# A change to a kernel

A Trainium2 kernel in Tile. Each change is traced through the code before it is run; then its result is given, and at the end why.

## The inputs

From the reference program:

~~~python
D_MODEL = 2048
BATCH = 1
SEQ = 256
DEPTH = 1
S5_WIDTH = D_MODEL // 4
S5_GROUP = 16
S5_GROUPS = S5_WIDTH // S5_GROUP
S5_STATE = 64
LRU_WIDTH = 3 * D_MODEL // 4
LRU_HEADS = 12
LRU_HEAD_DIM = LRU_WIDTH // LRU_HEADS
CONV_WIDTH = 4
LRU_C = 8.0
IN_COLS = S5_WIDTH + 2 * LRU_WIDTH + 2 * D_MODEL
MOE_GROUPS = 4
EXPERTS_PER_GROUP = 8
N_EXPERTS = MOE_GROUPS * EXPERTS_PER_GROUP
TOP_K = 2
EXPERT_FF = D_MODEL // 8
NORM_EPS = 1e-6
kernel_name = 'hybrid_s5_rglru_hmoe_block'
~~~

The reference program's inputs, by name, type and shape:

~~~text
x: float32 [1, 256, 2048]
norm_mix_w: float32 [1, 2048]
w_in: float32 [1, 2048, 7680]
b_gate: float32 [1, 4096]
s5_lam_re: float32 [1, 32, 64]
s5_lam_im: float32 [1, 32, 64]
s5_log_step: float32 [1, 32]
s5_b_re: float32 [1, 32, 64, 16]
s5_b_im: float32 [1, 32, 64, 16]
s5_c_re: float32 [1, 32, 16, 64]
s5_c_im: float32 [1, 32, 16, 64]
s5_d: float32 [1, 512]
s5_w_glu: float32 [1, 512, 512]
s5_b_glu: float32 [1, 512]
lru_conv_w: float32 [1, 4, 1536]
lru_conv_b: float32 [1, 1536]
lru_w_a: float32 [1, 12, 128, 128]
lru_b_a: float32 [1, 1536]
lru_w_x: float32 [1, 12, 128, 128]
lru_b_x: float32 [1, 1536]
lru_lambda: float32 [1, 1536]
w_proj_s5: float32 [1, 512, 2048]
w_proj_lru: float32 [1, 1536, 2048]
w_out: float32 [1, 2048, 2048]
norm_ffn_w: float32 [1, 2048]
w_router_group: float32 [1, 2048, 4]
b_router_group: float32 [1, 4]
w_router_expert: float32 [1, 2048, 32]
b_router_expert: float32 [1, 32]
w_e_gate: float32 [1, 32, 2048, 256]
w_e_up: float32 [1, 32, 2048, 256]
w_e_down: float32 [1, 32, 256, 2048]
norm_final_w: float32 [2048]
~~~

## The kernel

This version passes the check below. Parts that the changes do not touch are left out, as marked.

~~~python
import math
from contextlib import ExitStack
import concourse.bass as bass
import concourse.tile as tile
from concourse import mybir
from concourse.masks import make_identity
from concourse._compat import with_exitstack
F32 = mybir.dt.float32
F32R = mybir.dt.float32r
BF16 = mybir.dt.bfloat16
I32 = mybir.dt.int32
AF = mybir.ActivationFunctionType
ALU = mybir.AluOpType
AX = mybir.AxisListType
PSUM = bass.MemoryType.PSUM
DRAM = bass.MemoryType.DRAM
P = 128
T = 256
D = 2048
KD = 16
HEADS = 12
EPS = 1e-6
MAGIC = 12582912.0
LN2_HI = 0.693359375
LN2_LO = -2.12194440e-4
TWO_PI = (6.28125, 0.0019350051879882812, 2.0 * math.pi - 6.28125 - 0.0019350051879882812)
# ... lines 27 to 47 left out
):
    nc = tc.nc
    V, A, G, PE = nc.vector, nc.scalar, nc.gpsimd, nc.tensor
    AHEAD = 4000
    const = ctx.enter_context(tc.tile_pool(name="const", bufs=1))
    units = ctx.enter_context(tc.tile_pool(name="units", bufs=1))
    psum = ctx.enter_context(tc.tile_pool(name="psum", bufs=1, space=PSUM))
    dram = ctx.enter_context(tc.tile_pool(name="dram", bufs=1, space=DRAM))
    x1_d = dram.tile([T, D], F32, name="x1_d")
    uid = [0]
    def nm(s):
        uid[0] += 1
        return f"{s}_{uid[0]}"
    def acc_bank():
        return psum.tile([P, 512], F32, tag="acc", bufs=4, name=nm("acc"))
    def mid_bank():
        return psum.tile([P, 512], F32, tag="mid", bufs=2, name=nm("mid"))
    def aux_bank():
        return psum.tile([P, 512], F32, tag="aux", bufs=2, name=nm("aux"))
    ident = const.tile([P, P], F32, name="ident")
    make_identity(nc, ident)
    prm = const.tile([P, C_END], F32, name="prm")
    mhalf = const.tile([P, 2], F32, name="mhalf")
    V.memset(mhalf, -0.5)
    def col(c, i=0):
        return prm[:, c + i:c + i + 1]
    def split(src, n, pool=units, eng=V):
        hi = pool.tile([P, 1024], F32R, tag="whi", bufs=4, name=nm("whi"))
        lo = pool.tile([P, 1024], F32R, tag="wlo", bufs=4, name=nm("wlo"))
        with tc.high_priority(AHEAD):
            A.activation(hi[:, :n], src, AF.Copy)
            eng.tensor_tensor(lo[:, :n], src, hi[:, :n].bitcast(F32), op=ALU.subtract)
        return hi, lo
    def mm3(ps, whi, wlo, ahi, alo, first, last):
        PE.matmul(ps, whi, ahi, start=first, stop=False)
        PE.matmul(ps, whi, alo, start=False, stop=False)
        PE.matmul(ps, wlo, ahi, start=False, stop=last)
    def mm3w(ps, ahi, alo, whi, wlo, first, last):
        PE.matmul(ps, ahi, whi, start=first, stop=False)
        PE.matmul(ps, alo, whi, start=False, stop=False)
        PE.matmul(ps, ahi, wlo, start=False, stop=last)
    def rsqrt_small(pool, v, n, tag, between=None):
        r = pool.tile([P, n], F32, tag=tag, name=nm(tag))
        t = pool.tile([P, n], F32, tag=tag + "t", name=nm(tag))
        G.tensor_tensor(r, v, mhalf[:, :n], op=ALU.pow)
        if between is not None:
            between()
        V.tensor_tensor(t, r, r, op=ALU.mult)
        V.tensor_tensor(t, t, v, op=ALU.mult)
        V.tensor_scalar(t, t, -0.5, 1.5, op0=ALU.mult, op1=ALU.add)
        V.tensor_tensor(r, r, t, op=ALU.mult)
        return r
    mraw = ctx.enter_context(tc.tile_pool(name="mraw", bufs=1, reuse_waits="tile"))
    left = ExitStack()
    right = ExitStack()
    brp = left.enter_context(tc.tile_pool(name="brp", bufs=1, reuse_waits="tile"))
    hp = right.enter_context(tc.tile_pool(name="hp", bufs=1, side="right", reuse_waits="tile"))
    tb_ = right.enter_context(tc.tile_pool(name="tb_", bufs=1, side="right", reuse_waits="tile"))
    br_hi = brp.tile([P, KD, T], F32R, name="br_hi")
    br_lo = brp.tile([P, KD, T], F32R, name="br_lo")
    hT_hi = hp.tile([P, KD, T], F32R, name="hT_hi")
    hT_lo = hp.tile([P, KD, T], F32R, name="hT_lo")
    part = hp.tile([P, KD, T], F32, name="part")
    last_dma = [None]
    def load_unit(src, n):
        raw = mraw.tile([P, 2048], F32, tag="raw", bufs=3, name=nm("raw"))
        with tc.high_priority(AHEAD):
            last_dma[0] = nc.sync.dma_start(raw[:, :n], src).ins
        return raw
    rb = tb_.tile([P, T], F32, name="rb")
    with tc.tile_pool(name="xp", bufs=1, side="right", reuse_waits="tile") as xp:
        ones = xp.tile([P, P], F32, name="ones")
        V.memset(ones, 1.0)
        xt = xp.tile([P, KD, T], F32, name="xt")
        nc.gpsimd.dma_start(prm, prm_d)
        ssp = aux_bank()[:, :T]
        first_raw = mraw.tile([P, 2048], F32, tag="raw", bufs=3, name="raw_first")
# ... lines 125 to 133 left out
        for k4 in range(4):
            ks = slice(4 * k4, 4 * k4 + 4)
            sq = xp.tile([P, 4, T], F32, tag="sq", bufs=2, name=nm("sq"))
# ... lines 137 to 139 left out
        vv = xp.tile([P, T], F32, name="vv")
        t_ = xp.tile([P, T], F32, name="t_")
# ... lines 142 to 144 left out
        V.tensor_tensor(t_, rb, rb, op=ALU.mult)
        V.tensor_tensor(t_, t_, vv, op=ALU.mult)
        V.tensor_scalar(t_, t_, -0.5, 1.5, op0=ALU.mult, op1=ALU.add)
        V.tensor_tensor(rb, rb, t_, op=ALU.mult)
        for k in range(KD):
            xs = xp.tile([P, T], F32, tag="xs", bufs=2, name=nm("xs"))
# ... lines 151 to 155 left out
    wk = wks.enter_context(tc.tile_pool(name="wk", bufs=1, side="right", reuse_waits="tile"))
    half_b = tb_.tile([P, C_LAM - C_BGATE], F32, name="half_b")
    V.tensor_scalar(half_b, prm[:, C_BGATE:C_LAM], 0.5, None, op0=ALU.mult)
    def hcol(c, i=0):
        c = c - C_BGATE
        return half_b[:, c + i:c + i + 1]
    def exp_parts(z, n, tag):
        t = lambda s, dt=F32: wk.tile([P, n], dt, name=nm(tag + s))
        zc, kf, r, q = t("zc"), t("kf"), t("r"), t("q")
        V.tensor_scalar(zc, z, 88.0, -87.0, op0=ALU.min, op1=ALU.max)
        V.tensor_scalar(kf, zc, math.log2(math.e), MAGIC, op0=ALU.mult, op1=ALU.add)
        V.tensor_scalar(kf, kf, MAGIC, None, op0=ALU.subtract)
# ... lines 168 to 173 left out
        V.tensor_scalar(ei, kf, 127.0, None, op0=ALU.add)
        V.tensor_scalar(eo, ei, 23, None, op0=ALU.logical_shift_left)
        return eo.bitcast(F32), q
    zin = wk.tile([P, 28], F32, name="zin")
# ... lines 178 to 181 left out
    ex = wk.tile([P, 28], F32, name="ex")
    V.scalar_tensor_tensor(ex, q0, 1.0, E0, op0=ALU.add, op1=ALU.mult)
    step = ex[:, 0:16]
    ey = ex[:, 16:28]
    lw = wk.tile([P, 12], F32, name="lw")
    lw2 = wk.tile([P, 12], F32, name="lw2")
    sp = wk.tile([P, 12], F32, name="sp")
    V.tensor_scalar(lw, ey, 2.0, None, op0=ALU.add)
    V.reciprocal(lw, lw)
    V.tensor_tensor(lw, lw, ey, op=ALU.mult)
    V.tensor_tensor(lw2, lw, lw, op=ALU.mult)
# ... lines 193 to 195 left out
    V.scalar_tensor_tensor(sp, sp, 2.0, lw, op0=ALU.add, op1=ALU.mult)
    nl = wk.tile([P, 12], F32, name="nl")
    V.tensor_scalar(nl, prm[:, C_LAM:C_LAM + 12], -1.0, 0.0, op0=ALU.mult, op1=ALU.max)
    V.tensor_tensor(sp, sp, nl, op=ALU.add)
    sp2 = tb_.tile([P, 12], F32, name="sp2")
    sp4n = tb_.tile([P, 12], F32, name="sp4n")
    V.tensor_scalar(sp2, sp, 2.0, None, op0=ALU.mult)
    V.tensor_scalar(sp4n, sp, -4.0, None, op0=ALU.mult)
    t16 = lambda s: wk.tile([P, 16], F32, name=nm(s))
    lre, lim = prm[:, C_LRE:C_LRE + 16], prm[:, C_LIM:C_LIM + 16]
    zr, th = t16("zr"), t16("th")
    V.tensor_tensor(zr, lre, step, op=ALU.mult)
    V.tensor_tensor(th, lim, step, op=ALU.mult)
    E1, q1 = exp_parts(zr, 16, "e1")
    rho, rm1 = tb_.tile([P, 16], F32, name="rho"), t16("rm1")
    V.scalar_tensor_tensor(rho, q1, 1.0, E1, op0=ALU.add, op1=ALU.mult)
    V.tensor_tensor(rm1, q1, E1, op=ALU.mult)
# ... lines 213 to 215 left out
    V.tensor_scalar(kt, kt, MAGIC, None, op0=ALU.subtract)
# ... lines 217 to 219 left out
    V.tensor_scalar(hx, hx, 0.5, None, op0=ALU.mult)
    V.tensor_tensor(y2, hx, hx, op=ALU.mult)
# ... lines 222 to 227 left out
    V.scalar_tensor_tensor(sn, sn, 1.0, hx, op0=ALU.add, op1=ALU.mult)
    V.tensor_scalar(cs, cs, 1.0, None, op0=ALU.add)
    omc, nre, nim, den = t16("omc"), t16("nre"), t16("nim"), t16("den")
    cre, cim, ta, tb = t16("cre"), t16("cim"), t16("ta"), t16("tb")
    LOC = 17
    loc_c = tb_.tile([P, 16, LOC], F32, name="loc_c")
    loc_s = tb_.tile([P, 16, LOC], F32, name="loc_s")
    blk_c = tb_.tile([P, 16, LOC], F32, name="blk_c")
    blk_s = tb_.tile([P, 16, LOC], F32, name="blk_s")
    V.tensor_tensor(omc, sn, sn, op=ALU.mult)
    V.tensor_scalar(omc, omc, 2.0, None, op0=ALU.mult)
    V.tensor_scalar(loc_c[:, :, 1], omc, -1.0, 1.0, op0=ALU.mult, op1=ALU.add)
    V.scalar_tensor_tensor(loc_s[:, :, 1], sn, 2.0, cs, op0=ALU.mult, op1=ALU.mult)
    V.tensor_tensor(nre, rho, omc, op=ALU.mult)
    V.tensor_tensor(nre, rm1, nre, op=ALU.subtract)
    V.tensor_tensor(nim, rho, loc_s[:, :, 1], op=ALU.mult)
    V.tensor_tensor(den, lre, lre, op=ALU.mult)
    V.tensor_tensor(ta, lim, lim, op=ALU.mult)
    V.tensor_tensor(den, den, ta, op=ALU.add)
    V.reciprocal(den, den)
    V.tensor_tensor(ta, nre, lre, op=ALU.mult)
    V.tensor_tensor(tb, nim, lim, op=ALU.mult)
    V.tensor_tensor(ta, ta, tb, op=ALU.add)
    V.tensor_tensor(cre, ta, den, op=ALU.mult)
    V.tensor_tensor(ta, nim, lre, op=ALU.mult)
    V.tensor_tensor(tb, nre, lim, op=ALU.mult)
    V.tensor_tensor(ta, ta, tb, op=ALU.subtract)
    V.tensor_tensor(cim, ta, den, op=ALU.mult)
    bt = tb_.tile([P, 4, 2, P], F32, name="bt")
    cp = tb_.tile([P, 16, 2, 32], F32, name="cp")
    if True:
        s5bc = wk.tile([P, 4, 16, 16], F32, name="s5bc")
        nc.gpsimd.dma_start(s5bc, s5bc_d)
        bpad = wk.tile([P, 2, 16, 32], F32, name="bpad")
        G.memset(bpad, 0.0)
        G.memset(cp, 0.0)
        b1 = wk.tile([P, 16, 16], F32, name="b1")
        b2 = wk.tile([P, 16, 16], F32, name="b2")
# ... lines 266 to 276 left out
        for c in range(4):
            ps = aux_bank()
            for ri in range(2):
                PE.transpose(ps[:, ri * P:(ri + 1) * P],
                             bpad[:, ri, 4 * c:4 * c + 4, :].rearrange("p s i -> p (s i)"), ident)
            A.activation(bt[:, c], ps[:, :2 * P].rearrange("p (r n) -> p r n", r=2), AF.Copy)
    pt1 = wk.tile([P, 16, 8], F32, name="pt1")
    pt2 = wk.tile([P, 16, 8], F32, name="pt2")
# ... lines 285 to 306 left out
    V.tensor_tensor(rho16, rho, rho, op=ALU.mult)
    for _ in range(3):
        V.tensor_tensor(rho16, rho16, rho16, op=ALU.mult)
    d_loc = tb_.tile([P, 16, 16], F32, name="d_loc")
    d_blk = tb_.tile([P, 16, 16], F32, name="d_blk")
# ... lines 312 to 317 left out
    mp = mps.enter_context(tc.tile_pool(name="mp", bufs=1, side="right", reuse_waits="tile"))
    def in_unit(u, a_hi=hT_hi, a_lo=hT_lo, raw=None):
        raw = load_unit(w_in[u], 2048) if raw is None else raw
        ps = acc_bank()[:, :T]
        for hf in range(2):
            hi, lo = split(raw[:, hf * 1024:(hf + 1) * 1024], 1024)
            for kk in range(8):
                k = hf * 8 + kk
                cs_ = slice(kk * P, (kk + 1) * P)
                mm3(ps, hi[:, cs_], lo[:, cs_], a_hi[:, k, :], a_lo[:, k, :], k == 0, k == KD - 1)
        return ps
    uT = tb_.tile([P, 4, T], F32, name="uT")
    def s5_chunk(c):
        yps[c] = aux_bank()
        SB = 2
        for sb in range(4 // SB):
            bz = mp.tile([P, 2, SB, T], F32, tag="bz", bufs=2, name=nm("bz"))
            gz = mp.tile([P, 2, SB, T], F32, tag="gz", bufs=2, name=nm("gz"))
            s0 = 4 * c + sb * SB
            for i in range(SB):
                s = s0 + i
                q = s % 4
                rows = slice(32 * q, 32 * q + 32)
                ps = mid_bank()
                for ri in range(2):
                    PE.matmul(ps[:, ri * T:(ri + 1) * T], bt[rows, c, ri, :], uT[rows, c, :], start=True, stop=True,
                              tile_position=(32 * q, 0))
                p3 = ps.rearrange("p (r j t) -> p r j t", r=2, t=16)
                lc = loc_c[:, s, None, 0:16].to_broadcast([P, 16, 16])
                ls = loc_s[:, s, None, 0:16].to_broadcast([P, 16, 16])
                tt = mp.tile([P, 2, T], F32, tag="st", bufs=2, name=nm("st"))
# ... lines 349 to 356 left out
            d3 = mp.tile([P, SB * T], F32, tag="d3", bufs=1, name=nm("d3"))
            A.activation(d3.rearrange("p (s j t) -> p s j t", s=SB, t=16),
                         d_loc[:, s0:s0 + SB, None, :].to_broadcast([P, SB, 16, 16]), AF.Copy)
            bz4 = bz.rearrange("p r s (j t) -> p r s j t", t=16)
            gz4 = gz.rearrange("p r s (j t) -> p r s j t", t=16)
            def scan():
                for ri in range(2):
                    V.tensor_tensor_scan(gz[:, ri].rearrange("p s t -> p (s t)"), d3,
                                         bz[:, ri].rearrange("p s t -> p (s t)"), 0.0, op0=ALU.mult, op1=ALU.add)
            scan()
            w = lambda: mp.tile([P, SB, 16], F32, tag="cw", bufs=8, name=nm("cw"))
# ... lines 368 to 398 left out
            tr = mp.tile([P, SB, T], F32, tag="st", bufs=2, name=nm("so"))
            ti = mp.tile([P, SB, T], F32, tag="st", bufs=2, name=nm("so"))
# ... lines 401 to 406 left out
            for i in range(SB):
                s = s0 + i
                q = s % 4
                for ri in range(2):
                    PE.matmul(yps[c][32 * q:32 * q + 32, :T], cp[:, s, ri, :], bz[:, ri, i, :],
                              start=(ri == 0), stop=(ri == 1), tile_position=(0, 32 * q))
        V.scalar_tensor_tensor(uT[:, c, :], uT[:, c, :], col(C_S5D, c), yps[c][:, :T], op0=ALU.mult, op1=ALU.add)
    yps = {}
    for c in range(4):
        ps = in_unit(c, br_hi, br_lo, first_raw if c == 0 else None)
        with tc.high_priority(AHEAD):
            V.tensor_tensor(uT[:, c, :], ps, rb, op=ALU.mult)
    s5_chunk(0)
    lps_ = ExitStack()
    lp = lps_.enter_context(tc.tile_pool(name="lp", bufs=1, reuse_waits="tile"))
    HB = 3
    def lt(tag, n=T, dt=F32, bufs=1):
        return lp.tile([P, n], dt, tag=tag, bufs=bufs, name=nm(tag))
    def lru_head(h, ps_in, p_):
        wax = lt("wax", 2 * P)
        with tc.high_priority(AHEAD):
            nc.sync.dma_start(wax, w_ax[h])
        whi, wlo = lt("waxh", 2 * P, F32R), lt("waxl", 2 * P, F32R)
        A.activation(whi, wax, AF.Copy)
        V.tensor_tensor(wlo, wax, whi.bitcast(F32), op=ALU.subtract)
        xc = lt("xc", bufs=3)
        with tc.high_priority(AHEAD):
            A.activation(xc, ps_in, AF.Identity, bias=col(C_CONVB, h), scale=col(C_CONVW, 36 + h))
            for k in range(3):
# ... lines 436 to 438 left out
        xh, xl = lt("xh", dt=F32R), lt("xl", dt=F32R)
        A.activation(xh, xc, AF.Copy)
        V.tensor_tensor(xl, xc, xh.bitcast(F32), op=ALU.subtract)
        ps = mid_bank()
        for w in range(2):
            cs_ = slice(w * P, (w + 1) * P)
            mm3(ps[:, w * T:(w + 1) * T], whi[:, cs_], wlo[:, cs_], xh, xl, True, True)
        tr, ti = lt("tr", bufs=3), lt("ti", bufs=4)
        A.activation(tr, ps[:, :T], AF.Tanh, bias=hcol(C_BA, h), scale=0.5)
        A.activation(ti, ps[:, T:], AF.Tanh, bias=hcol(C_BX, h), scale=0.5)
        a_ = lt("a", bufs=4)
        A.activation(p_, tr, AF.Tanh, bias=sp2[:, h:h + 1], scale=sp2[:, h:h + 1])
        A.activation(a_, tr, AF.Exp, bias=sp4n[:, h:h + 1], scale=sp4n[:, h:h + 1])
        V.scalar_tensor_tensor(a_, a_, 1.0, p_, op0=ALU.add, op1=ALU.mult)
        V.scalar_tensor_tensor(a_, a_, -2.0, p_, op0=ALU.add, op1=ALU.mult)
        V.scalar_tensor_tensor(ti, ti, 1.0, xc, op0=ALU.add, op1=ALU.mult)
        return ti, a_
    def lru_tail(h, ti, a_, p_):
        V.scalar_tensor_tensor(p_, a_, 2.0, p_, op0=ALU.add, op1=ALU.mult)
        V.memset(p_[:, 0:1], 0.5)
        A.activation(a_, a_, AF.Copy, bias=1.0)
        V.tensor_tensor(ti, ti, p_, op=ALU.mult)
        V.tensor_tensor_scan(p_, a_, ti, 0.0, op0=ALU.mult, op1=ALU.add)
        V.tensor_tensor(p_, p_, part[:, 4 + h, :], op=ALU.mult)
        A.activation(br_hi[:, 4 + h, :], p_, AF.Copy)
        V.tensor_tensor(br_lo[:, 4 + h, :], p_, br_hi[:, 4 + h, :].bitcast(F32), op=ALU.subtract)
    def gate_lru(d):
        ps = in_unit(44 + d)
        with tc.high_priority(AHEAD):
            A.activation(part[:, d, :], ps, AF.Tanh, bias=hcol(C_BGATE, 16 + d), scale=0.5)
    for b in range(HEADS // HB):
        for i in range(HB):
            h = HB * b + i
            ps = in_unit(16 + h)
            with tc.high_priority(AHEAD):
                A.activation(part[:, 4 + h, :], ps, AF.Gelu_apprx_tanh)
        pb = lt("pb", HB * T, bufs=2).rearrange("p (h t) -> p h t", h=HB)
# ... lines 476 to 480 left out
        A.activation(pb, pb, AF.Sqrt, scale=0.25)
# ... lines 482 to 487 left out
    gsp = gsp_.enter_context(tc.tile_pool(name="gsp", bufs=1, reuse_waits="tile"))
    gs5 = gsp.tile([P, KD, T], F32, name="gs5")
    s5_chunk(2)
    for d in range(HEADS, KD):
        gate_lru(d)
    s5_chunk(3)
    for d in range(KD):
        raw = load_unit(w_plru[d], 1536)
        ps = acc_bank()[:, :T]
        for hf in range(2):
            hi, lo = split(raw[:, hf * 768:(hf + 1) * 768], 768)
            for kk in range(6):
                k = hf * 6 + kk
                cs_ = slice(kk * P, (kk + 1) * P)
                mm3(ps, hi[:, cs_], lo[:, cs_], br_hi[:, 4 + k, :], br_lo[:, 4 + k, :], k == 0, k == HEADS - 1)
        V.scalar_tensor_tensor(part[:, d, :], part[:, d, :], 1.0, ps, op0=ALU.add, op1=ALU.mult)
    for d in range(KD):
        ps = in_unit(28 + d)
        with tc.high_priority(AHEAD):
            A.activation(gs5[:, d, :], ps, AF.Tanh, bias=hcol(C_BGATE, d), scale=0.5)
    y_hi = mp.tile([P, 4, T], F32R, tag="bz", bufs=2, name="y_hi")
    y_lo = mp.tile([P, 4, T], F32R, tag="gz", bufs=2, name="y_lo")
    A.activation(uT, uT, AF.Gelu_apprx_tanh)
    A.activation(y_hi, uT, AF.Copy)
    V.tensor_tensor(y_lo, uT, y_hi.bitcast(F32), op=ALU.subtract)
    raw = load_unit(w_glu, 2048)
    for hf in range(2):
        hi, lo = split(raw[:, hf * 1024:(hf + 1) * 1024], 1024)
        for oo in range(2):
            o = 2 * hf + oo
            ps = acc_bank()[:, :T]
            for k in range(4):
                cs_ = slice((oo * 4 + k) * P, (oo * 4 + k + 1) * P)
                mm3(ps, hi[:, cs_], lo[:, cs_], y_hi[:, k, :], y_lo[:, k, :], k == 0, k == 3)
            tg = mp.tile([P, T], F32, tag="st", bufs=2, name=nm("tg"))
            A.activation(tg, ps, AF.Tanh, bias=hcol(C_BGLU, o), scale=0.5)
            V.scalar_tensor_tensor(tg, tg, 1.0, uT[:, o, :], op0=ALU.add, op1=ALU.mult)
            A.activation(br_hi[:, o, :], tg, AF.Copy, scale=0.5)
            V.scalar_tensor_tensor(br_lo[:, o, :], tg, 0.5, br_hi[:, o, :].bitcast(F32), op0=ALU.mult, op1=ALU.subtract)
    def mg(d):
        d = 4 + d if d < HEADS else d - HEADS
        return br_hi[:, d, :], br_lo[:, d, :]
    def merge(d):
        mh, ml = mg(d)
        v = part[:, d, :]
        A.activation(mh, v, AF.Copy, scale=0.5)
        V.scalar_tensor_tensor(ml, v, 0.5, mh.bitcast(F32), op0=ALU.mult, op1=ALU.subtract)
    for d4 in (3, 0, 1, 2):
        raw = load_unit(w_ps5[d4], 2048)
        for hf in range(2):
            hi, lo = split(raw[:, hf * 1024:(hf + 1) * 1024], 1024)
            for dd in range(2):
                d = 4 * d4 + 2 * hf + dd
                ps = acc_bank()[:, :T]
                for k in range(4):
                    cs_ = slice((dd * 4 + k) * P, (dd * 4 + k + 1) * P)
                    mm3(ps, hi[:, cs_], lo[:, cs_], br_hi[:, k, :], br_lo[:, k, :], k == 0, k == 3)
                tg = mp.tile([P, T], F32, tag="st", bufs=2, name=nm("tg"))
                V.scalar_tensor_tensor(tg, gs5[:, d, :], 1.0, ps, op0=ALU.add, op1=ALU.mult)
                V.tensor_tensor(part[:, d, :], tg, part[:, d, :], op=ALU.add)
                if d < HEADS:
                    merge(d)
    for d in range(HEADS, KD):
        merge(d)
    mps.close()
    gsp_.close()
    right.close()
    eraw = ctx.enter_context(tc.tile_pool(name="eraw", bufs=1, side="right", reuse_waits="tile"))
    rts = ExitStack()
    rt = rts.enter_context(tc.tile_pool(name="rt", bufs=1, side="right", reuse_waits="tile"))
    NE = 11
    ring = [(eraw, "eraw", NE)] * NE + [(mraw, "raw", 3)] * 3
    once = []
    loads = [0]
    early = {}
    order = [(0, 0), (0, 1), (0, 2), (0, 3), (1, 0), (1, 1), (1, 2), (1, 3), (0, 4), (0, 5), (2, 0), (2, 1)]
    PRE = {}
    for i in range(NE):
        PRE.setdefault((3, 3, 6, 6, 9, 9, 12, 12, 15, 15, 15)[i], []).append(order[i])
    def load_exp(e, j, q, pieces=(2048,)):
        if q == 0 and (e, j) in early:
            return early[e, j]
        if loads[0] >= len(ring) and once:
            pool, tag, bufs = once.pop()
        else:
            pool, tag, bufs = ring[loads[0] % len(ring)]
            loads[0] += 1
        raw = pool.tile([P, 2048], F32, tag=tag, bufs=bufs, name=nm("eraw"))
        a = 0
        for n in pieces:
            nc.sync.dma_start(raw[:, a:a + n], w_exp[e][:, j * 2048 + a:j * 2048 + a + n])
            a += n
        return raw
    x1 = rt.tile([P, 2, D], F32, tag="x1", name="x1")
    wr = rt.tile([P, KD, 36], F32, name="wr")
    rbias = rt.tile([P, 36], F32, name="rbias")
    with tc.high_priority(AHEAD):
        for h in range(2):
            nc.sync.dma_start(x1[:, h, :], x[h * P:(h + 1) * P, :])
        nc.gpsimd.dma_start(wr, wr_d)
        nc.gpsimd.dma_start(rbias, br_d.to_broadcast([P, 36]))
    V.tensor_tensor(wr, wr, prm[:, C_NFFN:C_NFFN + KD, None].to_broadcast([P, KD, 36]), op=ALU.mult)
    ss1 = rt.tile([P, 2, 4], F32, name="ss1")
    lgp = [mid_bank() for _ in range(2)]
    for nb in range(4):
        ps = [acc_bank() for _ in range(2)]
        for kg in range(4):
            raw = load_unit(w_out[nb, kg], 2048)
            for e, j in PRE.get(4 * nb + kg, ()):
                with tc.issue_after(last_dma[0]):
                    early[e, j] = load_exp(e, j, 0)
            for hf in range(2):
                hi, lo = split(raw[:, hf * 1024:(hf + 1) * 1024], 1024)
                for h in range(2):
                    for kk in range(2):
                        k = 4 * kg + 2 * hf + kk
                        cs_ = slice(kk * 512, (kk + 1) * 512)
                        mh, ml = mg(k)
                        ts_ = slice(h * P, (h + 1) * P)
                        mm3w(ps[h], mh[:, ts_], ml[:, ts_], hi[:, cs_], lo[:, cs_], k == 0, k == KD - 1)
        ns = slice(nb * 512, (nb + 1) * 512)
        with tc.high_priority(2 * AHEAD if nb == 3 else 0):
            for h in range(2):
                V.tensor_tensor(x1[:, h, ns], ps[h], x1[:, h, ns], op=ALU.add)
                pt = aux_bank()
                for kk in range(4):
                    PE.transpose(pt[:, kk * P:(kk + 1) * P], x1[:, h, nb * 512 + kk * P: nb * 512 + (kk + 1) * P], ident)
                xT = rt.tile([P, 4, P], F32, tag="xT", bufs=2, name=nm("xT"))
                if h == 0:
                    V.tensor_copy(xT, pt.rearrange("p (k t) -> p k t", k=4))
                else:
                    A.activation(xT, pt.rearrange("p (k t) -> p k t", k=4), AF.Copy)
                for kk in range(4):
                    k = 4 * nb + kk
                    PE.matmul(lgp[h][:, :36], xT[:, kk, :], wr[:, k, :], start=(k == 0), stop=(k == KD - 1))
            for h in range(2):
                A.activation(ps[h], x1[:, h, ns], AF.Square, accum_out=ss1[:, h, nb:nb + 1])
                nc.gpsimd.dma_start(x1_d[h * P:(h + 1) * P, ns], x1[:, h, ns])
    left.close()
    mo = ctx.enter_context(tc.tile_pool(name="mo", bufs=1, reuse_waits="tile"))
    eraw2 = rts.enter_context(tc.tile_pool(name="eraw2", bufs=1, reuse_waits="tile"))
    once += [(eraw2, "eraw2", 2)] * 2
    urgent = ExitStack()
    urgent.enter_context(tc.high_priority(2 * AHEAD))
    iota4 = mo.tile([P, 4], F32, name="iota4")
    G.iota(iota4, [[1, 4]], base=-64, channel_multiplier=0, allow_small_or_imprecise_dtypes=True)
    iota8 = mo.tile([P, 8], F32, name="iota8")
    G.iota(iota8, [[1, 8]], base=-64, channel_multiplier=0, allow_small_or_imprecise_dtypes=True)
    tri = mo.tile([P, P], BF16, name="tri")
    ones_b = mo.tile([P, P], BF16, name="ones_b")
    V.memset(ones_b, 1.0)
    G.affine_select(tri, ones_b, pattern=[[1, P]], compare_op=ALU.is_gt, fill=0.0, base=0, channel_multiplier=-1)
    val = mo.tile([P, 2, 10], F32, name="val")
    for h in range(2):
        G.iota(val[:, h, 0:1], [[1, 1]], base=1 + h * P, channel_multiplier=1, allow_small_or_imprecise_dtypes=True)
    ssum = mo.tile([P, 2], F32, name="ssum")
    V.tensor_reduce(ssum, ss1, axis=AX.X, op=ALU.add)
    V.tensor_scalar(ssum, ssum, 1.0 / D, EPS, op0=ALU.mult, op1=ALU.add)
    rstd = rsqrt_small(mo, ssum, 2, "rr")
    lg = mo.tile([P, 2, 36], F32, name="lg")
    for h in range(2):
        V.scalar_tensor_tensor(lg[:, h, :], lgp[h][:, :36], rstd[:, h:h + 1], rbias, op0=ALU.mult, op1=ALU.add)
    V.tensor_copy(val[:, :, 1], rstd)
    def bc(ap2, n):
        return ap2[:, :, None].to_broadcast([P, 2, n])
    def first_max(src, n, iota, tag, dt=F32):
        m = mo.tile([P, 2], F32, name=nm(tag + "m"))
        V.tensor_reduce(m, src, axis=AX.X, op=ALU.max)
        eq = mo.tile([P, 2, n], F32, name=nm(tag + "e"))
        V.tensor_tensor(eq, src, bc(m, n), op=ALU.is_equal)
        io = iota[:, None, :].to_broadcast([P, 2, n])
        V.scalar_tensor_tensor(eq, eq, -64.0, io, op0=ALU.mult, op1=ALU.add)
        ix = mo.tile([P, 2], F32, name=nm(tag + "i"))
        V.tensor_reduce(ix, eq, axis=AX.X, op=ALU.min)
        oh = mo.tile([P, 2, n], dt, name=nm(tag + "o"))
        V.scalar_tensor_tensor(oh, io, -64.0, bc(ix, n), op0=ALU.add, op1=ALU.is_equal)
        return m, ix, oh
    gl = lg[:, :, 0:4]
    gmax, gidx, goh = first_max(gl, 4, iota4, "g", BF16)
    pps = aux_bank()
    PE.matmul(pps[:, 0:4], tri, goh[:, 0, :], start=True, stop=True)
    PE.matmul(pps[:, 4:8], tri, goh[:, 1, :], start=True, stop=False)
    PE.matmul(pps[:, 4:8], ones_b, goh[:, 0, :], start=False, stop=True)
    posw = mo.tile([P, 2, 4], F32, name="posw")
    V.tensor_tensor(posw, goh, pps[:, 0:8].rearrange("p (h g) -> p h g", h=2), op=ALU.mult)
    key = mo.tile([P, 2], F32, name="key")
    V.tensor_reduce(key, posw, axis=AX.X, op=ALU.add)
    V.scalar_tensor_tensor(key, gidx, 256.0, key, op0=ALU.mult, op1=ALU.add)
    urgent.close()
    def experts_weights():
        ge = mo.tile([P, 2, 4], F32, name="ge")
        V.tensor_tensor(ge, gl, bc(gmax, 4), op=ALU.subtract)
        A.activation(ge, ge, AF.Exp)
        gtop = mo.tile([P, 2], F32, name="gtop")
        V.tensor_reduce(gtop, ge, axis=AX.X, op=ALU.add)
        V.reciprocal(gtop, gtop)
        es4 = mo.tile([P, 2, 4, 8], F32, name="es4")
        V.tensor_tensor(es4, lg[:, :, 4:36].rearrange("p h (g e) -> p h g e", g=4),
                        goh[:, :, :, None].to_broadcast([P, 2, 4, 8]), op=ALU.mult)
        es = mo.tile([P, 2, 8], F32, name="es")
        V.tensor_reduce(es, es4.rearrange("p h g e -> p h e g"), axis=AX.X, op=ALU.add)
        m1, _, oh1 = first_max(es, 8, iota8, "x")
        V.scalar_tensor_tensor(es, oh1, -1e30, es, op0=ALU.mult, op1=ALU.add)
        m2, _, oh2 = first_max(es, 8, iota8, "y")
        dd = mo.tile([P, 2], F32, name="dd")
        V.tensor_tensor(dd, m2, m1, op=ALU.subtract)
        A.activation(dd, dd, AF.Exp)
        w1 = mo.tile([P, 2], F32, name="w1")
        V.tensor_scalar(w1, dd, 1.0, None, op0=ALU.add)
        V.reciprocal(w1, w1)
        V.tensor_tensor(w1, w1, gtop, op=ALU.mult)
        V.tensor_tensor(dd, dd, w1, op=ALU.mult)
        V.tensor_tensor(oh1, oh1, bc(w1, 8), op=ALU.mult)
        V.tensor_tensor(oh2, oh2, bc(dd, 8), op=ALU.mult)
        V.tensor_tensor(val[:, :, 2:10], oh1, oh2, op=ALU.add)
    cnti = mo.tile([P, 1], I32, name="cnti")
    def group_sizes():
        cps = acc_bank()
        PE.matmul(cps[:, 0:4], ones_b, goh[:, 0, :], start=True, stop=False)
        PE.matmul(cps[:, 0:4], ones_b, goh[:, 1, :], start=False, stop=True)
        cnt = mo.tile([P, 1], F32, name="cnt")
        V.tensor_reduce(cnt, cps[:, 0:4], axis=AX.X, op=ALU.max)
        V.tensor_copy(cnti, cnt)
    second = {}
    def moe_pass(q):
        iotag = (rt if q == 0 else second["pool"]).tile([P, 4, P], F32, bufs=2 if q == 0 else 1, tag="xT" if q == 0 else "xgh", name=nm("iotag"))
        G.iota(iotag, [[256, 4], [1, P]], base=128 * q - 128 * 256, channel_multiplier=0,
               allow_small_or_imprecise_dtypes=True)
        sel = (rt if q == 0 else second["pool"]).tile([P, 2, 4, P], F32, tag="sel" if q == 0 else "xg", name=nm("sel"))
        sl = mo.tile([P, 4, 10], F32, tag="sl", name=nm("sl"))
        gi = mo.tile([P, 4], I32, tag="gi", name=nm("gi"))
        si = mo.tile([P, 4], I32, tag="si", name=nm("si"))
        tm = mo.tile([P, 4], F32, tag="tm", name=nm("tm"))
        rc = mo.tile([P, 4, 8], F32, tag="rc", name=nm("rc"))
        last_sel = [None]
        def places(gs):
            n = len(gs)
            g0 = gs[0]
            for h in range(2):
                last_sel[0] = V.tensor_scalar(sel[:, h, g0:g0 + n, :], iotag[:, g0:g0 + n, :], key[:, h:h + 1], None,
                                              op0=ALU.is_equal).ins
        def slots():
            sps = acc_bank()
            for g in range(4):
                for h in range(2):
                    PE.matmul(sps[:, 10 * g:10 * g + 10], sel[:, h, g, :], val[:, h, :], start=(h == 0), stop=(h == 1))
            V.tensor_copy(sl, sps[:, :40].rearrange("p (g c) -> p g c", g=4))
            V.tensor_scalar(gi, sl[:, :, 0], -1.0, 0.0, op0=ALU.add, op1=ALU.max)
            V.tensor_scalar(tm, sl[:, :, 0], 0.0, 4096.0, op0=ALU.is_equal, op1=ALU.mult)
            V.scalar_tensor_tensor(si, sl[:, :, 0], -1.0, tm, op0=ALU.add, op1=ALU.add)
            V.tensor_tensor(rc, sl[:, :, 2:10], sl[:, :, 1:2].to_broadcast([P, 4, 8]), op=ALU.mult)
        xg, xgh, xgl = {}, {}, {}
        def pool_of(g):
            return mo if g % 2 == 0 else second["pool"]
        def gather(g):
            xg[g] = second["pool"].tile([P, D], F32, tag="xg" if g % 2 else "xg0", name=nm("xg"))
            G.indirect_dma_start(out=xg[g], out_offset=None, in_=x1_d,
                                 in_offset=bass.IndirectOffsetOnAxis(ap=gi[:, g:g + 1], axis=0))
        def turn(g, direct=False):
            xgh[g] = pool_of(g).tile([P, KD, P], F32R, tag="xgh", name=nm("xgh"))
            xgl[g] = pool_of(g).tile([P, KD, P], F32R, tag="xgl", name=nm("xgl"))
            for k4 in range(4):
                pt = acc_bank() if direct else aux_bank()
                for kk in range(4):
                    k = 4 * k4 + kk
                    dst, ks = pt[:, kk * P:(kk + 1) * P], slice(k * P, (k + 1) * P)
                    if direct:
                        for h in range(2):
                            PE.matmul(dst, x1[:, h, ks], sel[:, h, g, :], start=(h == 0), stop=(h == 1))
                    else:
                        PE.transpose(dst, xg[g][:, ks], ident)
                for kk in range(4):
                    k = 4 * k4 + kk
                    src = pt[:, kk * P:(kk + 1) * P]
                    A.activation(xgh[g][:, k, :], src, AF.Copy, scale=col(C_NFFN, k))
                    V.scalar_tensor_tensor(xgl[g][:, k, :], src, col(C_NFFN, k), xgh[g][:, k, :].bitcast(F32),
                                           op0=ALU.mult, op1=ALU.subtract)
        acts = {}
        def gate_up(e, mid=None):
            g = e // 8
            ps = mid_bank()
            for pt_ in range(4):
                raw = load_exp(e, pt_, q)
                for qq in range(2):
                    hi, lo = split(raw[:, qq * 1024:(qq + 1) * 1024], 1024)
                    for kk in range(2):
                        k = 4 * pt_ + 2 * qq + kk
                        cs_ = slice(kk * 512, (kk + 1) * 512)
                        mm3w(ps, xgh[g][:, k, :], xgl[g][:, k, :], hi[:, cs_], lo[:, cs_], k == 0, k == KD - 1)
                if pt_ == 1 and mid is not None:
                    mid()
            ac = mo.tile([P, 256], F32, tag="ac", bufs=1, name=nm("ac"))
            with tc.high_priority(2 * AHEAD):
                A.activation(ac, ps[:, 0:256], AF.Silu, scale=sl[:, g, 1:2])
                V.scalar_tensor_tensor(ac, ps[:, 256:512], rc[:, g, e % 8:e % 8 + 1], ac, op0=ALU.mult, op1=ALU.mult)
            acts[e] = ac
        aT = {}
        def turn_act(e):
            pt = aux_bank()
            for f in range(2):
                PE.transpose(pt[:, f * P:(f + 1) * P], acts[e][:, f * P:(f + 1) * P], ident)
            if q == 0 and e < 2:
                both = rt.tile([P, 2, D], F32R, tag="x1", name=nm("both"))
                ah, al = both[:, 0, 0:256], both[:, 0, 256:512]
            elif e < 31:
                ah = second["pool"].tile([P, 256], F32R, tag="ah", bufs=1, name=nm("ah"))
                al = second["pool"].tile([P, 256], F32R, tag="al", bufs=1, name=nm("al"))
            else:
                both = mo.tile([P, KD, P], F32R, tag="xgh", name="both").rearrange("p k n -> p (k n)")
                ah, al = both[:, 0:256], both[:, 256:512]
            with tc.high_priority(2 * AHEAD):
                A.activation(ah, pt[:, :256], AF.Copy)
                V.tensor_tensor(al, pt[:, :256], ah.bitcast(F32), op=ALU.subtract)
            aT[e] = (ah, al)
        og = {}
        def down(e, mid=None):
            g, j = e // 8, e % 8
            if j == 0:
                og[g] = [acc_bank() for _ in range(4)]
                if g == 3:
                    for nb in range(1, 4):
                        PE.matmul(og[g][nb], ident, xg[g][:, nb * 512:(nb + 1) * 512], start=True, stop=False)
            ah, al = aT[e]
            for f in range(2):
                sizes = [1024] * 2 if e < 31 else [1024, 512, 512] if f else [1024] * 2
                raw = load_exp(e, 4 + f, q, sizes if e == 31 else [2048])
                fs = slice(f * P, (f + 1) * P)
                at = 0
                for n in sizes:
                    hi, lo = split(raw[:, at:at + n], n, eng=G if e == 31 and f == 0 and at else V)
                    for nn in range(n // 512):
                        cs_ = slice(nn * 512, (nn + 1) * 512)
                        mm3w(og[g][at // 512 + nn], ah[:, fs], al[:, fs], hi[:, cs_], lo[:, cs_],
                             j == 0 and f == 0 and (g < 3 or at + nn == 0), j == 7 and f == 1)
                    at += n
                if f == 0 and mid is not None:
                    mid()
        def finish(g):
            wfin = second["wfin"]
            st = mo.tile([P, 4], F32, tag="st4", bufs=2, name=nm("st4"))
            s1 = mo.tile([P, 1], F32, tag="s1", bufs=2, name=nm("s1"))
            def rms():
                V.tensor_reduce(s1, st, axis=AX.X, op=ALU.add)
                var = V.tensor_scalar(s1, s1, 1.0 / D, EPS, op0=ALU.mult, op1=ALU.add).ins
                return rsqrt_small(mo, s1, 1, "rf"), var
            bank = lambda nb: slice(nb * 512, (nb + 1) * 512)
            if g < 3:
                res = xg[g]
                for nb in range(4):
                    V.tensor_tensor(res[:, bank(nb)], og[g][nb], res[:, bank(nb)], op=ALU.add)
                    A.activation(og[g][nb], res[:, bank(nb)], AF.Square, accum_out=st[:, nb:nb + 1])
                r, _ = rms()
                V.scalar_tensor_tensor(res, res, r, wfin, op0=ALU.mult, op1=ALU.mult)
                scatter(g, res, 0, D)
                return
            res = second["pool"].tile([P, D], F32, tag="xg0", name="res")
            first, junk = xg[g][:, bank(0)], xg[g]
            V.tensor_tensor(first, og[g][0], first, op=ALU.add)
            V.scalar_tensor_tensor(junk[:, bank(1)], first, 1.0, first, op0=ALU.mult, op1=ALU.mult, accum_out=st[:, 0:1])
            for nb in range(1, 4):
                A.activation(junk[:, bank(2)], og[g][nb], AF.Square, accum_out=st[:, nb:nb + 1])
            r, var = rms()
            with tc.issue_after(var):
                for nb in (2, 3):
                    V.tensor_tensor(res[:, bank(nb)], og[g][nb], wfin[:, bank(nb)], op=ALU.mult)
            V.tensor_scalar(res[:, bank(2)], res[:, bank(2)], r, None, op0=ALU.mult)
            A.activation(res[:, bank(3)], res[:, bank(3)], AF.Copy, scale=r)
            for nb in (0, 1):
                V.scalar_tensor_tensor(res[:, bank(nb)], og[g][nb] if nb else first, r, wfin[:, bank(nb)], op0=ALU.mult, op1=ALU.mult)
            n = D // 2
            one = scatter(g, res, n, D)
            two = scatter(g, res, 0, n)
            tc.declare_no_dep(two.ins, one.ins, reason="different columns")
        def scatter(g, res, a, b):
            return G.indirect_dma_start(out=out, out_offset=bass.IndirectOffsetOnAxis(ap=si[:, g:g + 1], axis=0),
                                        in_=res[:, a:b], in_offset=None, element_offset=a,
                                        bounds_check=T - 1, oob_is_err=False)
        with tc.high_priority(2 * AHEAD):
            places([0])
            if q == 0:
                turn(0, True)
            with tc.issue_after(last_sel[0]):
                if q == 0:
                    experts_weights()
                places([1, 2, 3])
            slots()
        if q == 0:
            group_sizes()
        else:
            gather(0)
            turn(0)
        for e in range(33):
            if e == 3 and q == 0:
                rts.close()
                second["pool"] = mo2 = ctx.enter_context(tc.tile_pool(name="mo2", bufs=1, reuse_waits="tile"))
                second["wfin"] = wfin = mo2.tile([P, D], F32, name="wfin")
                gather(0)
                nc.gpsimd.dma_start(wfin, wfin_d.to_broadcast([P, D]))
            if e < 32:
                if e % 8 == 4 and e < 24:
                    gather(e // 8 + 1)
                gate_up(e, (lambda: turn_act(e - 1)) if e else None)
                if e % 8 == 6 and e < 24:
                    turn(e // 8 + 1)
            if e:
                down(e - 1, (lambda: turn_act(31)) if e == 31 else None)
                if e % 8 == 0:
                    finish(e // 8 - 1)
    moe_pass(0)
    big = nc.values_load(cnti[0:1, 0:1], min_val=0, max_val=T)
    with tc.If(big > P):
        moe_pass(1)
def _layout(i):
    import numpy as np
    c = np.ascontiguousarray
    def cols(a):
        return np.asarray(a).reshape(-1, P).T
    def st(a):
        return np.asarray(a).reshape(16, 2, 64).transpose(1, 2, 0).reshape(P, 16)
    a = {k: np.asarray(v) for k, v in i.items()}
    prm = np.concatenate([
        cols(a["norm_mix_w"][0]), cols(a["b_gate"][0]), cols(a["s5_d"][0]), cols(a["s5_b_glu"][0]),
        cols(a["lru_conv_w"][0]), cols(a["lru_conv_b"][0]), cols(a["lru_b_a"][0]), cols(a["lru_b_x"][0]),
        cols(a["lru_lambda"][0]), cols(a["norm_ffn_w"][0]),
        st(a["s5_lam_re"][0]), st(a["s5_lam_im"][0]),
        st(np.broadcast_to(a["s5_log_step"][0][:, None], (32, 64))),
    ], axis=1)
    bre, bim = (a[n][0].reshape(16, 2, 64, 16).transpose(1, 2, 0, 3).reshape(P, 256) for n in ("s5_b_re", "s5_b_im"))
    cre, cim = (a[n][0].reshape(16, 2, 16, 64).transpose(1, 3, 0, 2).reshape(P, 256) for n in ("s5_c_re", "s5_c_im"))
    s5bc = np.concatenate([bre, bim, cre, cim], axis=1).reshape(P, 4, 16, 16)
    wr = np.concatenate([a["w_router_group"][0], a["w_router_expert"][0]], axis=1)
    wr = wr.reshape(KD, P, 36).transpose(1, 0, 2)
    br = np.concatenate([a["b_router_group"][0], a["b_router_expert"][0]])[None, :]
    w_in = a["w_in"][0].reshape(KD, P, 60, P).transpose(2, 1, 0, 3).reshape(60, P, 2048)
    w_ax = np.concatenate([a["lru_w_a"][0], a["lru_w_x"][0]], axis=2)
    w_glu = a["s5_w_glu"][0].reshape(4, P, 4, P).transpose(1, 2, 0, 3).reshape(P, 2048)
    w_ps5 = a["w_proj_s5"][0].reshape(4, P, 4, 4, P).transpose(2, 1, 3, 0, 4).reshape(4, P, 2048)
    w_plru = a["w_proj_lru"][0].reshape(HEADS, P, KD, P).transpose(2, 1, 0, 3).reshape(KD, P, 1536)
    w_out = a["w_out"][0].reshape(4, 4, P, 4, 512).transpose(3, 0, 2, 1, 4).reshape(4, 4, P, 2048)
    gu = np.concatenate([a["w_e_gate"][0], a["w_e_up"][0]], axis=2)
    gu = gu.reshape(32, KD, P, 512).transpose(0, 2, 1, 3).reshape(32, P, KD * 512)
    dn = a["w_e_down"][0].reshape(32, 2, P, D).transpose(0, 2, 1, 3).reshape(32, P, 2 * D)
    w_exp = np.concatenate([gu, dn], axis=2)
    xT = a["x"][0].reshape(T, KD, P).transpose(2, 1, 0)
    arrays = [a["x"][0], xT, prm, s5bc, wr, br, a["norm_final_w"][None, :], w_in, w_ax, w_glu, w_ps5, w_plru, w_out, w_exp]
    return [c(v) for v in arrays]
_NAMES = ["x", "xT", "prm", "s5bc", "wr", "br", "wfin", "w_in", "w_ax", "w_glu", "w_ps5", "w_plru", "w_out", "w_exp"]
def build(nc, laid):
    args = [nc.dram_tensor(f"in_{n}_dram", v.shape, mybir.dt.from_np(v.dtype), kind="ExternalInput").ap()
            for n, v in zip(_NAMES, laid)]
    args.append(nc.dram_tensor("out_0_dram", (T, D), F32, kind="ExternalOutput").ap())
    with tile.TileContext(nc, schedule_with_timeline_sim=True) as tc:
        block_kernel(tc, *args)
def kernel(**inputs):
    import concourse.bacc as _bacc
    from concourse.bass_utils import run_bass_kernel_spmd as _run
    nc = _bacc.Bacc("TRN2", target_bir_lowering=False, num_devices=1)
    laid = _layout(inputs)
    build(nc, laid)
    r = _run(nc, [{f"in_{n}_dram": v for n, v in zip(_NAMES, laid)}], core_ids=[0])
    return r.results[0]["out_0_dram"].reshape(1, T, D)
~~~

## The check

Each version is built for the chip and then run in the instruction-level simulator with its race detector on. The run must end, and the outputs must be finite and agree with the reference within bounds. A version can fail by a data race, a semaphore race, a deadlock, NaN or inf, wrong values, a read of memory that it has not written, or a refusal by the build. The simulator fills memory that was never written with NaN and refuses most reads of bytes that still belong to an earlier tile. Tile gives a tile its slot at its first write; tiles of one tag take their slots in the order in which the code first writes them, while other ready work may be reordered; a deadlock over slots is found when the kernel is built. The race detector takes semaphore waits and drains, with what follows from them, as order. Queue order serves between TensorE's matmuls and transposes, except in the row-tile case below; on another engine it does not order a compute instruction's write after an earlier compute instruction's read, whatever the distance. It also counts as data races, when nothing orders them, two engines on one PSUM bank and 32-partition quadrant, reads included; two matmuls from different row tiles of one tiling mode into one bank and quadrant; and two Pool instructions in which different Q7 cores both read or both write the same 16 partitions, the cores being counted from each operand's start partition. A wait on an engine's compute instruction covers its earlier compute instructions. Most reads of SBUF or PSUM bytes last written under another tensor's name are refused, padding included.

## Change 1, to the kernel above

~~~diff
--- before.py
+++ after.py
@@ -587,39 +587,46 @@
         nc.gpsimd.dma_start(wr, wr_d)
         nc.gpsimd.dma_start(rbias, br_d.to_broadcast([P, 36]))
     V.tensor_tensor(wr, wr, prm[:, C_NFFN:C_NFFN + KD, None].to_broadcast([P, KD, 36]), op=ALU.mult)
-    ss1 = rt.tile([P, 2, 4], F32, name="ss1")
+    ss1 = rt.tile([P, 2, 5], F32, name="ss1")
     lgp = [mid_bank() for _ in range(2)]
-    for nb in range(4):
-        ps = [acc_bank() for _ in range(2)]
-        for kg in range(4):
-            raw = load_unit(w_out[nb, kg], 2048)
-            for e, j in PRE.get(4 * nb + kg, ()):
+    blocks = [(0, 512), (512, 512), (1024, 512), (1536, 256), (1792, 256)]
+    unit = 0
+    for nb, (n0, nw) in enumerate(blocks):
+        ps = [acc_bank()[:, :nw] for _ in range(2)]
+        kw = 1024 // nw
+        for k0 in range(0, KD, 2 * kw):
+            raw = load_unit(w_out[unit // 4, unit % 4], 2048)
+            for e, j in PRE.get(unit, ()):
                 with tc.issue_after(last_dma[0]):
                     early[e, j] = load_exp(e, j, 0)
+            unit += 1
             for hf in range(2):
                 hi, lo = split(raw[:, hf * 1024:(hf + 1) * 1024], 1024)
                 for h in range(2):
-                    for kk in range(2):
-                        k = 4 * kg + 2 * hf + kk
-                        cs_ = slice(kk * 512, (kk + 1) * 512)
+                    for kk in range(kw):
+                        k = k0 + kw * hf + kk
+                        cs_ = slice(kk * nw, (kk + 1) * nw)
                         mh, ml = mg(k)
                         ts_ = slice(h * P, (h + 1) * P)
                         mm3w(ps[h], mh[:, ts_], ml[:, ts_], hi[:, cs_], lo[:, cs_], k == 0, k == KD - 1)
-        ns = slice(nb * 512, (nb + 1) * 512)
-        with tc.high_priority(2 * AHEAD if nb == 3 else 0):
+        ns = slice(n0, n0 + nw)
+        with tc.high_priority(2 * AHEAD if nb == 4 else 0):
             for h in range(2):
                 V.tensor_tensor(x1[:, h, ns], ps[h], x1[:, h, ns], op=ALU.add)
-                pt = aux_bank()
-                for kk in range(4):
-                    PE.transpose(pt[:, kk * P:(kk + 1) * P], x1[:, h, nb * 512 + kk * P: nb * 512 + (kk + 1) * P], ident)
-                xT = rt.tile([P, 4, P], F32, tag="xT", bufs=2, name=nm("xT"))
-                if h == 0:
-                    V.tensor_copy(xT, pt.rearrange("p (k t) -> p k t", k=4))
-                else:
-                    A.activation(xT, pt.rearrange("p (k t) -> p k t", k=4), AF.Copy)
-                for kk in range(4):
-                    k = 4 * nb + kk
-                    PE.matmul(lgp[h][:, :36], xT[:, kk, :], wr[:, k, :], start=(k == 0), stop=(k == KD - 1))
+            for k0 in range(0, nw // P, 2):
+                for h in range(2):
+                    pt = aux_bank()
+                    for kk in range(2):
+                        c0 = n0 + (k0 + kk) * P
+                        PE.transpose(pt[:, kk * P:(kk + 1) * P], x1[:, h, c0:c0 + P], ident)
+                    xT = rt.tile([P, 2, P], F32, tag="xT", bufs=3, name=nm("xT"))
+                    if h == 0:
+                        V.tensor_copy(xT, pt[:, :2 * P].rearrange("p (k t) -> p k t", k=2))
+                    else:
+                        A.activation(xT, pt[:, :2 * P].rearrange("p (k t) -> p k t", k=2), AF.Copy)
+                    for kk in range(2):
+                        k = n0 // P + k0 + kk
+                        PE.matmul(lgp[h][:, :36], xT[:, kk, :], wr[:, k, :], start=(k == 0), stop=(k == KD - 1))
             for h in range(2):
                 A.activation(ps[h], x1[:, h, ns], AF.Square, accum_out=ss1[:, h, nb:nb + 1])
                 nc.gpsimd.dma_start(x1_d[h * P:(h + 1) * P, ns], x1[:, h, ns])
@@ -633,6 +640,8 @@
     G.iota(iota4, [[1, 4]], base=-64, channel_multiplier=0, allow_small_or_imprecise_dtypes=True)
     iota8 = mo.tile([P, 8], F32, name="iota8")
     G.iota(iota8, [[1, 8]], base=-64, channel_multiplier=0, allow_small_or_imprecise_dtypes=True)
+    iota_p = mo.tile([P, P], F32, name="iota_p")
+    G.iota(iota_p, [[1, P]], base=0, channel_multiplier=0, allow_small_or_imprecise_dtypes=True)
     tri = mo.tile([P, P], BF16, name="tri")
     ones_b = mo.tile([P, P], BF16, name="ones_b")
     V.memset(ones_b, 1.0)
@@ -710,9 +719,6 @@
         V.tensor_copy(cnti, cnt)
     second = {}
     def moe_pass(q):
-        iotag = (rt if q == 0 else second["pool"]).tile([P, 4, P], F32, bufs=2 if q == 0 else 1, tag="xT" if q == 0 else "xgh", name=nm("iotag"))
-        G.iota(iotag, [[256, 4], [1, P]], base=128 * q - 128 * 256, channel_multiplier=0,
-               allow_small_or_imprecise_dtypes=True)
         sel = (rt if q == 0 else second["pool"]).tile([P, 2, 4, P], F32, tag="sel" if q == 0 else "xg", name=nm("sel"))
         sl = mo.tile([P, 4, 10], F32, tag="sl", name=nm("sl"))
         gi = mo.tile([P, 4], I32, tag="gi", name=nm("gi"))
@@ -720,12 +726,10 @@
         tm = mo.tile([P, 4], F32, tag="tm", name=nm("tm"))
         rc = mo.tile([P, 4, 8], F32, tag="rc", name=nm("rc"))
         last_sel = [None]
-        def places(gs):
-            n = len(gs)
-            g0 = gs[0]
+        def places(g):
             for h in range(2):
-                last_sel[0] = V.tensor_scalar(sel[:, h, g0:g0 + n, :], iotag[:, g0:g0 + n, :], key[:, h:h + 1], None,
-                                              op0=ALU.is_equal).ins
+                last_sel[0] = V.tensor_scalar(sel[:, h, g, :], iota_p, float(256 * (g - 64) + 128 * q) , key[:, h:h + 1],
+                                              op0=ALU.add, op1=ALU.is_equal).ins
         def slots():
             sps = acc_bank()
             for g in range(4):
@@ -863,13 +867,14 @@
                                         in_=res[:, a:b], in_offset=None, element_offset=a,
                                         bounds_check=T - 1, oob_is_err=False)
         with tc.high_priority(2 * AHEAD):
-            places([0])
+            places(0)
             if q == 0:
                 turn(0, True)
             with tc.issue_after(last_sel[0]):
                 if q == 0:
                     experts_weights()
-                places([1, 2, 3])
+                for g in range(1, 4):
+                    places(g)
             slots()
         if q == 0:
             group_sizes()
@@ -924,6 +929,8 @@
     w_ps5 = a["w_proj_s5"][0].reshape(4, P, 4, 4, P).transpose(2, 1, 3, 0, 4).reshape(4, P, 2048)
     w_plru = a["w_proj_lru"][0].reshape(HEADS, P, KD, P).transpose(2, 1, 0, 3).reshape(KD, P, 1536)
     w_out = a["w_out"][0].reshape(4, 4, P, 4, 512).transpose(3, 0, 2, 1, 4).reshape(4, 4, P, 2048)
+    narrow = a["w_out"][0][:, 1536:].reshape(2, 8, P, 2, 256).transpose(3, 0, 2, 1, 4).reshape(1, 4, P, 2048)
+    w_out = np.concatenate([w_out[:3], narrow])
     gu = np.concatenate([a["w_e_gate"][0], a["w_e_up"][0]], axis=2)
     gu = gu.reshape(32, KD, P, 512).transpose(0, 2, 1, 3).reshape(32, P, KD * 512)
     dn = a["w_e_down"][0].reshape(32, 2, P, D).transpose(0, 2, 1, 3).reshape(32, P, 2 * D)
~~~

### Trace

1. The hunks, in order.
- Hunk 1: the output projection goes from four 512-wide blocks to three of 512 and two of 256. `ss1` becomes [P, 2, 5]. `ps` is an `acc` bank cut to `nw` columns. A counter `unit` indexes `w_out` and `PRE`. Transposes go two per `aux` bank. `xT` becomes [P, 2, P] with tag "xT", `bufs=3`. The `lgp` matmuls use `k = n0 // P + k0 + kk`.
- Hunk 2: a new tile `iota_p` [P, P] in `mo`, written by `G.iota`.
- Hunk 3: `iotag` and its `G.iota` are removed (tag "xT" in `rt` for q = 0, tag "xgh" in `mo2` for q = 1).
- Hunk 4: `places(g)` handles one group, with `iota_p` plus the immediate `256 * (g - 64) + 128 * q`, compared with `key`.
- Hunk 5: the calls become `places(0)` and a loop over g = 1..3.
- Hunk 6: `_layout` replaces `w_out[3]` by `narrow`.

2. Do the units cover the contraction? For nw = 512, kw = 2 and k0 = 0, 4, 8, 12, which gives four units per block and units 0..11 over blocks 0..2. There `k = k0 + 2*hf + kk`, as before. For nw = 256, kw = 4 and k0 = 0, 8. Block 3 takes units 12 and 13, block 4 takes units 14 and 15. Unit 12 gives k = 0..3 (hf 0) and 4..7 (hf 1); unit 13 gives 8..15. `cs_` ends at 4·256 = 1024, the width of `hi`. `first` holds at k = 0 and `last` at k = 15 for each `ps[h]`, each in its own bank. The `PRE` keys 3, 6, 9, 12, 15 are all met, since `unit` is read before `unit += 1`.

3. Does `narrow` match? `w_out[:, 1536:]` is [2048, 512]. The reshape (2, 8, P, 2, 256) names row = (kh·8 + kk8)·128 + p and column = b·256 + n. The transpose (3, 0, 2, 1, 4) gives (b, kh, p, kk8, n), so unit index = 2b + kh and free index = kk8·256 + n. Unit 12 is `w_out[3, 0]`: b = 0, kh = 0, columns 1536..1791, k = 0..7. Unit 15 is b = 1, kh = 1: columns 1792..2047, k = 8..15. The kernel reads offset hf·1024 + kk·256, so kk8 = 4hf + kk and k = 8kh + 4hf + kk. The concatenation is again [4, 4, P, 2048]. Layout and loop agree.

4. The router matmuls. Block 0 has k0 = 0, 2, giving k = 0..3; block 2 gives 8..11. Block 3 has `nw // P` = 2, k0 = 0 only, and k = 1536/128 + kk = 12, 13. Block 4 gives 14, 15. `c0` equals k·128 in each case. `lgp[0]` and `lgp[1]` are separate `mid` tiles, so alternating h opens no second group in one bank. Only `pt[:, :2 * P]` is read, which is exactly what the two transposes wrote.

5. Slots. Each `pt` (2 `aux` slots) is released by its copy, and each `xT` (3 slots) by its two matmuls. On TensorE each trip's matmuls are written before the next trip's transposes, so no transpose waits on a later instruction. `acc` has 4 slots and takes two tiles per block; each is freed by its `AF.Square` write, which needs only `x1`. Block 4 reuses the slots of block 2. With `iotag` gone, `xT` is the only printed user of tag "xT" in `rt`, so `bufs=3` conflicts with nothing. No cycle appears.

6. `ss1`. Columns nb = 0..4 are written for both h by `accum_out=ss1[:, h, nb:nb + 1]`, with `ps[h]` and `x1[:, h, ns]` both `nw` wide. `V.tensor_reduce(ssum, ss1, ...)` sums five written columns covering 2048 features. The `x1_d` stores cover the same five ranges.

7. Does the new constant match `key`? `first_max` forms `eq*(-64) + io`, and takes the minimum as `ix`, then `oh = (io - 64 == ix)`. If `iota4` with `base=-64` holds i − 64, the maximum's entry is i − 128, the others are at least −64, so `ix` = g − 128. The one-hot test io − 64 = i − 128 is consistent with that. Under the other reading, io = i, the old `oh` test would give ix = g − 64; but `base=-64` is printed, and `val` uses `base=1 + h * P` as an added start value (token number plus one, undone by `sl - 1` in `gi`). So `gidx` = g − 128.

The passing code confirms it: `key = gidx*256 + pos` was compared with `iotag` = `128*q - 128*256` + 256g + p = 256(g − 128) + 128q + p. The new comparand is p + 256(g − 64) + 128q, which is 16384 higher. Numbers: `key` lies in −32768 .. 256·(−125) + 255 = −31745. The new comparand for g = 0, q = 0 runs −16384 .. −16257, and for g = 3 runs −15616 .. −15489; q = 1 adds 128. The ranges never meet, so every element of `sel` is 0.

8. Following zero `sel`. `turn(0, True)` yields zero `xgh`, `xgl`. `slots()` yields `sl` = 0, so `gi` = max(−1, 0) = 0, `tm` = 4096, `si` = −1 + 4096 = 4095, `rc` = 0. Each `gather(g)` reads row 0 of `x1_d`, which is written and in range. `ac` is Silu(0) times zero, `og` adds nothing, and `finish` normalises row 0 of `x1`, which is finite with `EPS`. Each `scatter` has `bounds_check=T - 1, oob_is_err=False` and 4095 > 255, so every row is dropped without error. The second pass, if `big > P`, is the same. No row of `out` is ever written. No instruction in the kernel reads `out`, so no refused read arises on the printed lines; the returned array holds the fill of never-written memory, which is NaN. Parts of `down`, `finish` and `gate_up` are left out and are not relied on.

9. Legality and order of the new operands. `V.tensor_scalar` takes an immediate first and the fp32 pointer scalar `key[:, h:h + 1]` second, one pointer only, with all operands in SBUF from partition 0. The Trainium skill's page "DVE: scalar operands, raw-bit mode, write accounting and state across instructions" states that an immediate is fp32 whatever the other scalar's dtype, so the mix is described there. `iota_p` is written whole before `places` reads it, also inside the `If`. Its Pool neighbours are the `iota8` write and `affine_select` on `tri`: different tiles, all starting at partition 0, so each core keeps its own 16 partitions. The removed iota ordered only the writes of `iotag`; `xgh` in `mo2` keeps its tag release.

10. Space. `rt` "xT" falls from 2 × 2 KiB to 3 × 1 KiB. `mo` grows by 512 B per partition and stays live beside `mo2`. The total is not formed here; a refusal is possible but not shown.

11. Weighing. The projection rewrite, layout, slots and `ss1` close. The fault in step 7 is certain on every schedule: no token is selected, all scatters are out of range and skipped, and `out` stays unwritten. A space refusal would come earlier but is only possible. The expected first failure is NaN in the output; finite wrong values would follow only if the output buffer started with finite contents.

Verdict before the run: it produces NaN or inf (chance of passing: 2 in 100).

### Result

The version produced NaN or inf.

~~~text
output 0 (1, 256, 2048): relative error nan (under 2e-2 is asked for); farthest at (0, 0, 0): nan for 13.771068572998047; 524288 of 524288 elements are not finite
~~~

## Trying a fix

Steps 7 and 8 found this fault: `256 * (g - 64)` misses the g - 128 base of `key`, so `sel` is zero and every scatter row drops. The message's 524288 non-finite elements are all 256 × 2048 of `out`, never written.

~~~diff
--- before.py
+++ after.py
@@ -729,5 +729,5 @@
         def places(g):
             for h in range(2):
-                last_sel[0] = V.tensor_scalar(sel[:, h, g, :], iota_p, float(256 * (g - 64) + 128 * q) , key[:, h:h + 1],
+                last_sel[0] = V.tensor_scalar(sel[:, h, g, :], iota_p, float(256 * (g - 128) + 128 * q), key[:, h:h + 1],
                                               op0=ALU.add, op1=ALU.is_equal).ins
         def slots():
~~~

The comparand becomes p + 256(g − 128) + 128q, exactly the value the removed `iotag` held, and every such integer is exact in fp32. `sel` is one-hot again, so `si` names real rows. No tile, wait or space total changes, and the version already built and ran to its end. The remaining risk is a fault in the narrow blocks or router sums that the NaN hid; steps 2 to 6 hold on recounting. Chance of passing: 93 in 100.

The patched version passed the check.

The pass confirms the new constant and that the build fits; the patched version was not run on a chip. The patch cures the fault, adds no order and keeps the whole change. A base of -16384 in the `G.iota` of `iota_p`, with the immediate as it was, would also do. The run does not show whether the `tc.If(big > P)` pass ran, so q = 1 is not proven. No hunk was tested alone.

## Why change 1 failed

The deciding rule comes from the code: an equality selects the right rows only if both sides count from one base, and nothing if their ranges never meet. `iota4` starts at −64 and `first_max` adds −64 more at the maximum, so `key` counts from 256 · (−128). Before the change, the `base=128 * q - 128 * 256` of `iotag` matched it.

A chip would be harmed too, by the code's arithmetic (not run): no token is selected and no result reaches `out`. Only the NaN is the simulator's.

The trace in hindsight. Step 7 decided it, and step 8 followed it to the unwritten `out`. One sentence of step 8 is false: it says parts of `down`, `finish` and `gate_up` are left out, but the listing prints all three whole. The conclusion of step 8 stands. The failing run already settled the space doubt of step 10, since that version built and ran to an output, and the doubt of step 11 on the initial contents of `out`. The patched version differs in one constant, so the projection rewrite, `narrow`, the slots and `ss1` (steps 2 to 6) pass together in the simulator. Step 10 formed no total.

To carry over. When an iota table with a base is replaced by a plain iota plus an immediate, recompute the range of the value it is compared with from its producer (here the `base=-64` of `iota4` and the −64 that `first_max` adds at the maximum) and check that both sides give the same number for the same place; ranges that never meet select nothing, and ranges that only overlap can still select the wrong rows. A scatter with `oob_is_err=False` hides an empty selection until the output is read.
